# A change to a kernel

A Trainium2 kernel in raw Bass. Each change is traced through the code before it is run; then its result is given, and at the end why.

## The inputs

From the reference program:

~~~python
D_MODEL = 1024
BATCH = 1
SEQ = 1024
DEPTH = 2
DEC_BATCH = 1
DEC_SEQ = 64
PAST_LEN = 1024
CHUNK = 64
Q_BLOCK = 128
FOX_HEADS = 8
FOX_HD = 64
FOX_W = FOX_HEADS * FOX_HD
FOX_SCALE = FOX_HD ** -0.5
SWA_HEADS = 8
SWA_KV_HEADS = 2
SWA_GROUP = SWA_HEADS // SWA_KV_HEADS
SWA_HD = 64
SWA_W = SWA_HEADS * SWA_HD
SWA_KV_W = SWA_KV_HEADS * SWA_HD
SWA_SCALE = SWA_HD ** -0.5
SWA_WINDOW = 128
SWA_BACK_CHUNKS = SWA_WINDOW // CHUNK
SWA_KEEP = SWA_WINDOW
MIX_W = FOX_W + SWA_W
IN_SPLITS = (FOX_W, 2 * FOX_W, 3 * FOX_W, 3 * FOX_W + FOX_HEADS, 3 * FOX_W + FOX_HEADS + SWA_W, 3 * FOX_W + FOX_HEADS + SWA_W + SWA_KV_W)
IN_COLS = 3 * FOX_W + FOX_HEADS + SWA_W + 2 * SWA_KV_W
N_MEM = 256
MEM_HEADS = 4
MEM_HD = 128
MEM_W = MEM_HEADS * MEM_HD
MEM_SCALE = MEM_HD ** -0.5
D_FF = 2816
CONV_W = 3
ROPE_THETA = 10000.0
EPS = 1e-6
NEG = -1e30
kernel_name = 'hymba_fox_swa_sink_convglu_stream_step'
~~~

The reference program's inputs, by name, type and shape:

~~~text
x_prompt: float32 [1, 1024, 1024]
x_sample: float32 [1, 64, 1024]
mem_prompt: float32 [1, 256, 1024]
cache_fox_k: float32 [2, 1, 1024, 8, 64]
cache_fox_v: float32 [2, 1, 1024, 8, 64]
cache_fox_logf: float32 [2, 1, 1024, 8]
cache_swa_k: float32 [2, 1, 128, 2, 64]
cache_swa_v: float32 [2, 1, 128, 2, 64]
cache_mem_k: float32 [2, 1, 256, 4, 128]
cache_mem_v: float32 [2, 1, 256, 4, 128]
state_conv: float32 [2, 1, 2, 2816]
ln_mix: float32 [2, 1024]
w_in: float32 [2, 1024, 2312]
b_f: float32 [2, 8]
swa_sinks: float32 [2, 8]
w_out: float32 [2, 1024, 1024]
ln_mem: float32 [2, 1024]
ln_memtok: float32 [2, 1024]
w_mq: float32 [2, 1024, 512]
w_mk: float32 [2, 1024, 512]
w_mv: float32 [2, 1024, 512]
w_mo: float32 [2, 512, 1024]
ln_ffn: float32 [2, 1024]
w_up: float32 [2, 1024, 5632]
w_conv: float32 [2, 3, 2816]
b_conv: float32 [2, 2816]
w_down: float32 [2, 2816, 1024]
ln_final: float32 [1024]
~~~

## The kernel

This version passes the check below. Parts that the changes do not touch are left out, as marked.

~~~python
from contextlib import ExitStack, contextmanager
import numpy as np
import concourse.bass as bass
from concourse import mybir
F32 = mybir.dt.float32
F32R = mybir.dt.float32r
ACT = mybir.ActivationFunctionType
ALU = mybir.AluOpType
ds = bass.ds
DEPTH, D, SEQ, DEC, PAST = 2, 1024, 1024, 64, 1024
T = SEQ + DEC
KT = D // 128
FOX_H, HD = 8, 64
SWA_H, SWA_KV = 8, 2
PAIRS = FOX_H // 2
MEM, MEM_H = 256, 4
FF = 2816
FT = FF // 128
NB = SEQ // 128
KEEP = 128
EPS = 1e-6
NEG = -1e30
CH = [(0, 384), (384, 768), (768, T)]
# ... lines 24 to 45 left out
    def at(self, kind, more=0, scale=1):
        value = self.n[kind] * scale + more
        for turn, per in self.loops:
            if per[kind]:
                value = turn * (per[kind] * scale) + value
        return value
# ... lines 52 to 65 left out
    def add(self, kind, k=1):
        self.n[kind] += k
# ... lines 68 to 74 left out
    before = dict(place.n)
# ... lines 76 to 78 left out
    place.n = dict(before)
# ... lines 80 to 83 left out
    place.n = {k: before[k] + turns * per[k] for k in before}
# ... lines 85 to 92 left out
def slab_places():
    where, at = {}, [0]
    def put(key, n):
        where[key] = [at[0] + j for j in range(n)]
        at[0] += n
    put("f", 2)
    for p in range(PAIRS):
        if p % 2 == 0:
            put(("k", p), 2)
            put(("q", p), 2)
        put(("ck", p), 2)
        put(("v", p), 2)
        put(("cv", p), 2)
        if p % 2 == 0:
# ... lines 107 to 113 stand in the diff
    for p in range(PAIRS):
        put(("win", p), 1)
# ... lines 116 to 122 stand in the diff
        put(("mv", m), 2)
    put(("mq", 0), 2)
    for m in range(MEM_H):
        put(("mem", m), 1)
        if m < MEM_H - 1:
# ... lines 128 to 136 left out
    put(("down", FT // 2 - 1), 4)
    assert at[0] + 2 == N_SLABS
    return where
def slab_order():
    order = ["f", ("k", 0), ("q", 0), ("v", 0)]
# ... lines 142 to 155 stand in the diff
        order += [(part, f) for f in (2 * g, 2 * g + 1) for part in ("gate", "val")]
        if g:
            order.append(("down", g - 1))
    order.append(("down", FT // 2 - 1))
    return order
# ... lines 161 to 166 left out
def encoder_step(nc, xT, memT, slabs, layer_c, final_c, clogf, swa_tail_k, swa_tail_v,
                 o_y, o_fk, o_fv, o_lf, o_sk, o_sv, o_mk, o_mv, o_cv, o_tk, o_tv):
    ctx = ExitStack()
    with ctx:
        def sem(name):
            return ctx.enter_context(nc.semaphore(name))
        at = [(nc.sbuf_base + 31) // 32 * 32]
        def here(name, shape, dt, offset):
            return nc.alloc_sbuf_tensor_at(name, shape, dt, offset=offset)
# ... lines 176 to 182 left out
        HH, HL = (sb(n, [128, KT, T], F32R) for n in ("HH", "HL"))
# ... lines 184 to 206 left out
        RC = sb("RC", [128, 3, 2])
        QSH, QSL = (sb(n, [128, 128], F32R) for n in ("QSH", "QSL"))
        U0 = at[0]
        QH, QL = (sb(n, [128, T], F32R) for n in ("QH", "QL"))
        KH0, VH0 = at[0], at[0] + 2 * 4 * T
        KH, KL = (sb(n, [128, T], F32R) for n in ("KH", "KL"))
        VH, VL = (sb(n, [128, 9 * 128], F32R) for n in ("VH", "VL"))
        T32 = sb("T32", [128, T])
        XR0 = at[0]
        XR = sb("XR", [128, 3, T])
        PR0 = at[0]
        PR = sb("PR", [128, 3, T])
        PT0 = at[0]
# ... lines 220 to 223 left out
        SQ = [here(f"SQ{i}", [128, T], F32, o) for i, o in enumerate((PR0, PR0 + 4 * T, PR0 + 8 * T, PT0 + 4 * T, XR0 + 8 * T))]
        SQS = len(SQ)
        SQ_MO = [here(f"SQM{i}", [128, T], F32, o)[:] for i, o in enumerate((KH0, KH0 + 4 * T, VH0, VH0 + 4 * 1152))] + [SQ[4][:]]
        SQ = [t[:] for t in SQ]
# ... lines 228 to 230 left out
        assert 4 * N_C8 <= 8 * T and XR0 + 4 * KT * MEM <= PR0
        causal = here("causal", [128, 128], F32, VH0)
        tail_mask = here("tail_mask", [128, DEC], F32, VH0 + 4 * 128)
        FZ = here("FZ", [8, T], F32, KH0)
        FA = here("FA", [8, T], F32, KH0 + 4 * T)
# ... lines 236 to 241 stand in the diff
        MH = here("MH", [128, KT, MEM], F32R, HH0 + MEM_AT)
        ML = here("ML", [128, KT, MEM], F32R, HH0 + 4 * T * KT + MEM_AT)
        PW = here("PW", [128, 3, 512], F32, PR0)
        RX = here("RX", [128, T], F32, PR0 + 4 * 1536)
        QLS, MQLS = (here(n, [128, T], F32, o)[:] for n, o in (("QLS", U0 + 4 * T), ("MQLS", XR0 + 4 * T)))
        GXH, GXL = here("GXH", [128, T], F32R, XR0 - 4 * T), here("GXL", [128, T], F32R, PR0 + 4 * 1536)
        MQH, MQL = (here(n, [128, T], F32R, XR0 + 4 * T * i) for i, n in enumerate(("MQH", "MQL")))
        QUERIES = [(QH, QL), (MQH, MQL)]
        G1H, G1L = (here(n, [128, 2, T], F32R, U0 + i * 8 * T) for i, n in enumerate(("G1H", "G1L")))
        GP = here("GP", [128, 2, T + 4], F32, U0 + 16 * T)
# ... lines 252 to 257 left out
        PS = ctx.enter_context(nc.psum_tensor("PS", [128, 8 * 512], F32))
# ... lines 259 to 270 left out
        x_in = [sem(f"x_in{i}") for i in range(KT)]
        ident_in, const_in, mem_in, const_ok, memset_ok = (sem(n) for n in ("ident_in", "const_in", "mem_in", "const_ok", "memset_ok"))
        raw_in = [sem(f"raw_in{i}") for i in range(4)]
        w_hi, w_ready, w_used = sem("w_hi"), sem("w_ready"), sem("w_used")
        full = [sem("full0"), sem("full1")]
        free = [sem("free0"), sem("free1")]
        third_free = sem("third_free")
        part_full = sem("part_full")
        g_full, g_free = sem("g_full"), sem("g_free")
        hi_done = sem("hi_done")
        act_self, dve_self = sem("act_self"), sem("dve_self")
        e_ready = sem("e_ready")
        p_ready = sem("p_ready")
        p_used = sem("p_used")
        pt_used = sem("pt_used")
        o_full, o_free = sem("o_full"), sem("o_free")
        t32_out = sem("t32_out")
        sq_ready, sq_used = sem("sq_ready"), sem("sq_used")
        msq_ready, msq_used, mstat_ready, rm_ready = (sem(n) for n in ("msq_ready", "msq_used", "mstat_ready", "rm_ready"))
# ... lines 290 to 297 stand in the diff
        k32_out = sem("k32_out")
        y_ready = sem("y_ready")
        block = ctx.enter_context(nc.Block())
        def bank(i):
# ... lines 302 to 305 left out
        def over_tile(place, op, last_reader=False):
            s = place.bank_set()
            for src, a, b in parts(s):
                ins = op(src, a, b)
                if last_reader:
                    ins.then_inc(third_free if a == 768 else free[s], 1)
# ... lines 312 to 314 left out
        def tile_parts(key, out):
            return [("tile", key, c, out) for c in range(len(CH))]
        def down_parts(key, rows):
            return [("down", key, m, c, rows) for m in range(KT) for c in range(len(CH))]
        def memory_parts():
            return [("memory", part, m) for part in ("mk", "mv") for m in range(MEM_H)]
        def quanta(part):
            return 2 if part[0] == "down" else KT
        def spread(parts, slots):
            out = [[], [], []]
            whole, part = parts[:-1], parts[-1]
            for gap, p in zip(slots, whole):
                out[gap].append((p, quanta(p), True))
            rest = slots[len(whole):]
            for j, gap in enumerate(rest):
                n = quanta(part) * (j + 1) // len(rest) - quanta(part) * j // len(rest)
                out[gap].append((part, n, j == len(rest) - 1))
            return out
        def fox_fill(pair):
            n = 13
            key, query = (("k", pair + 1), ("q", pair + 1)) if pair < PAIRS - 1 else ("wk", ("wq", 0))
            k, q = tile_parts(key, "T32"), tile_parts(query, "QL")
            fill = {n - 1: spread(k[:2], (0, 1, 2)), n: spread(k[2:] + q[:2], (0, 1, 2)), n + 1: spread(q[2:], (0, 1, 2))}
            if pair:
# ... lines 339 to 349 stand in the diff
            fill = {c - 1: spread(third[c:c + 1], (0, 1, 2)) for c in range(len(CH))}
            fill |= {c + 7: spread(fourth[c:c + 1], (0, 1, 2)) for c in range(len(CH))}
            return fill | {m + 13: spread(d[3 * m:3 * m + 3], (0, 1, 2)) for m in range(KT)}
        def ended(fill, s, gap):
# ... lines 354 to 363 left out
        def with_rows(steps, rows):
            for k, st in enumerate(steps):
                st["rows"], st["first"] = rows, k == 0
            return steps
        def fox_steps(pair):
            steps = []
            order = []
# ... lines 371 to 389 left out
            tiles = [(j * 128, 128) for j in range(PAST // 128)]
            steps.insert(0, dict(kind="fox_s", pair=pair, width=PAST + DEC, heads=1,
                              pieces=[("set", 0, 0, PAST, XR[:, 2, 0:PAST], big, None),
                                      ("group", 0, PAST, DEC, XR[:, 2, PAST:T], NM1, None)],
# ... lines 394 to 400 stand in the diff
                n = 128 if i == 0 else 256
                steps.append(dict(kind="swa", i=i, pair=pair, width=512, heads=2,
                                  pieces=[("set", 512 * h, 256 * h, n, band[:, 256 - n:256],
                                           NSK[:, 2 * pair + h:2 * pair + h + 1], 2 * pair + h) for h in range(2)],
                                  groups=[[(256 * h + 128 * j, 128) for j in range(n // 128) for h in range(2)]],
                                  plan=both(n // 128, max(0, i - 1)),
                                  outs=[(kv, 64, 128 * h, 64 * h, i * 128, 128) for h in range(2)], scale=FOX_SCALE))
            steps.insert(0, dict(kind="swa_s", pair=pair, width=KEEP + DEC, heads=1,
                              pieces=[("set", 0, 0, KEEP + DEC, zero[:].to_broadcast([128, KEEP + DEC]),
# ... lines 410 to 416 stand in the diff
            steps = [dict(kind="mem", i=i, head=head, width=2 * MEM, heads=2,
                          pieces=[("set", 512 * h, MEM * h, MEM, zero[:].to_broadcast([128, MEM]), big, None) for h in range(2)],
                          groups=[[(MEM * h + 128 * j, 128) for j in range(MEM // 128) for h in range(2)]],
                          plan=both(MEM // 128, head * 2),
# ... lines 421 to 426 left out
        V_GROUPS = [[0, 1, 2], [3, 4], [5, 6], [7, 8]]
# ... lines 428 to 433 left out
        def _(sp):
# ... lines 435 to 447 left out
            sp.dma_start(MR[:, :, :], memT).then_inc(mem_in, 16)
# ... lines 449 to 477 left out
        def _(pe0):
# ... lines 479 to 485 left out
            def mm(pe, *a, **k):
                ins = pe.matmul(*a, **k)
# ... lines 488 to 501 left out
            def at(s, c):
                return THIRD if c == 2 else s * 1024 + c * 512
# ... lines 504 to 516 left out
            def done(s):
                signal(full[s], now=True)
                filled = free[s], place.set_count(2)
# ... lines 520 to 532 left out
            def project(pe, key, xh, xl, chunks, fresh=None):
                s = claim(pe)
                for half in range(2):
                    slot = slab(pe, key)
                    for ks in ((0, 1), (2,), (3,)):
                        steps = []
                        for k in ks:
                            kt = half * 4 + k
                            if fresh is not None and k == ks[-1]:
                                pe.wait_ge(h_ready, place.at("ntile", fresh + kt + 1))
                            steps.append([(w[:, slot, k * 128:(k + 1) * 128], x[:, kt, :])
                                          for w, x in ((WH, xh), (WH, xl), (WL, xh))])
                        products(pe, s, steps, chunks, kt == 1, kt == KT - 1)
                    if half == 0:
                        signal(w_used, now=True)
                filled = done(s)
                signal(w_used)
                return filled
# ... lines 551 to 574 left out
            def down(pe, rows, keys):
                slots = None
                for m in range(KT):
                    s = claim(pe)
                    if m % 4 == 0:
                        slots = slab_pair(pe, keys[m // 4])
                    steps = [[(w[:, slots[r], (m % 4) * 128:(m % 4 + 1) * 128], x)
                              for w, x in ((WH, rows[r][0]), (WH, rows[r][1]), (WL, rows[r][0]))] for r in range(2)]
                    if m % 4 < 3:
                        products(pe, s, steps, CH, True, True)
                    else:
                        products(pe, s, steps[:1], CH, True, False)
                        signal(w_used, now=True)
                        products(pe, s, steps[1:], CH, False, True)
                    done(s)
                    if m % 4 == 3:
                        signal(w_used)
# ... lines 592 to 674 left out
            def value_tiles(pe, src, tiles_of, rows_of, filled):
                pe.wait_ge(*filled)
                for tiles in tiles_of:
                    wait_apart(pe, const_ok, 5, [(g_free, place.at("group", 1))])
                    b = 6 + place.n["group"] % 2
                    for j, tile in enumerate(tiles):
                        rows = rows_of(tile)
# ... lines 682 to 685 left out
            def value_hook(pe, filled):
                value_tiles(pe, T32, V_GROUPS, own_values, filled)
                held_groups[:] = [place.at("group", 2)] * len(held_groups)
            def scores(pe, st):
                s = claim(pe)
                o = s * 1024
                def product(out, width, lh, ll, rh, rl, mask=None):
                    for a, b, last in ((lh, rh, False), (lh, rl, False), (ll, rh, True)):
                        for c in range(0, width, 512):
                            e = min(width, c + 512)
                            mm(pe, PS[:, out + c:out + e], a, b[:, c:e], start=(a is lh and b is rh),
                               stop=last and not (mask is not None and e == width))
                    if mask is not None:
                        n = mask.shape[1]
                        mm(pe, PS[:, out + width - n:out + width], ident_r[:], mask[:], start=False, stop=True)
# ... lines 701 to 705 left out
                elif st["kind"] == "fox_s":
                    slots = slab_pair(pe, ("ck", st["pair"]))
                    for j in range(2):
                        product(o + 512 * j, 512, QSH[:], QSL[:], WH[:, slots[j], :], WL[:, slots[j], :])
# ... lines 710 to 724 stand in the diff
                    for b in range(2):
                        r = slice((2 * i + b) * 128, (2 * i + b + 1) * 128)
                        product(o + 512 * b, MEM, qh[:, r], ql[:, r], KH[:, h * MEM:(h + 1) * MEM], KL[:, h * MEM:(h + 1) * MEM])
                else:
                    slot = slab(pe, ("mem", st["head"]))
                    st["slot"] = slot
                    qh, ql = QUERIES[st["head"] % 2]
# ... lines 732 to 741 left out
            def transposes(pe, st, s):
                pe.wait_ge(p_ready, place.at("step", s + 1))
# ... lines 744 to 797 left out
            def attention(pe, steps, fill, hooks):
# ... lines 799 to 819 left out
            def own_values(tile):
                return 128 if tile < NB else DEC
            def layer(pe, l):
# ... lines 823 to 826 left out
                own = project(pe, ("v", 0), HH, HL, CH)
                for pair in range(PAIRS):
                    if pair == 0:
                        hooks = {0: lambda: value_hook(pe, own)}
                        if l == 0:
                            hooks[1] = lambda: mem_stat(pe)
# ... lines 833 to 851 stand in the diff
                attention(pe, mem_steps(), mem_fill(), {})
                pe.wait_ge(o_free, place.at("step", 1))
                down(pe, MEM_ROWS[2:], [("mo", 1, 0), ("mo", 1, 1)])
                def up(pe, f, fresh=None):
# ... lines 856 to 891 left out
        def _(act0):
# ... lines 893 to 895 left out
            def copy(act, out, in_):
                return act.activation(out, in_, ACT.Copy)
            def wait_own(act, ins):
                ins.then_inc(act_self, 1)
                place.add("self")
                act.wait_ge(act_self, place.at("self"))
            def hi(act, pieces):
                for out, in_ in pieces:
                    ins = copy(act, out, in_)
                ins.then_inc(hi_done, 1)
            def filled(act):
                wait_read(act, place)
                place.add("use")
                place.add("third")
            def parts_filled(act):
                act.wait_ge(third_free, place.at("third", 1))
# ... lines 912 to 919 left out
            def value_groups(act, groups, rows_of, first=0):
                for tiles in groups:
                    areas = group_areas([(0, rows_of(t)) for t in tiles])
                    group_hi(act, areas, VH[:, (first + tiles[0]) * 128:])
# ... lines 924 to 954 left out
            def memory_tile(act, kt):
                if kt == 0:
                    act.wait_ge(mem_in, place.at("layer", 32, 16))
                act.activation(MH[:, kt, :], MR[:, kt, :], ACT.Copy, scale=LC[0][:, C_TOK + kt:C_TOK + kt + 1]).then_inc(hi_done, 1)
            def attention(act, steps, fill, before, hooks):
# ... lines 960 to 966 left out
                for s in range(n + 3):
# ... lines 968 to 977 left out
                    if s < n:
# ... lines 979 to 984 left out
                        for h, (a, b) in enumerate(step_areas(st)):
# ... lines 986 to 990 left out
                            ins = act.activation(p, p, ACT.Exp,
                                                 bias=NM[:, s % 3, h:h + 1], scale=-1.0, accum_out=SM[:, s % 3, h:h + 1])
                        ins.then_inc(e_ready, 1)
                    if s >= 3:
                        act.wait_ge(o_full, place.at("step", s - 2))
# ... lines 996 to 1005 left out
            def down(act, gains=None, last=False, squares=SQ):
                for m in range(KT):
                    if gains is not None or last:
                        wait_read(act, place)
                        residual(act, m, gains, squares)
                    place.add("use")
# ... lines 1012 to 1021 stand in the diff
            for kt in range(KT):
                act0.wait_ge(x_in[kt], 16)
                residual(act0, kt, LC[0][:, C_MIX:C_MIX + KT], SQ)
            split_sums(act0)
            def layer(act, l):
# ... lines 1027 to 1037 left out
                act.wait_ge(lf_ready, place.at("layer", 1))
                act.dma_start(o_lf[l], FL[:]).then_inc(lf_out, 16)
                act.wait_ge(c_ready, place.at("layer", 1))
                act.dma_start(decays, C8[:]).then_inc(c_stored, 16)
                def biases(pair):
                    wait_all_read(act, place)
                    act.wait_ge(c_stored, place.at("layer", 16, 16))
                    act.wait_ge(lf_out, place.at("layer", 16, 16))
                    for h in range(2):
                        row = decays[pair * 2 + h:pair * 2 + h + 1, :]
                        act.dma_start(XR[:, h, 0:SEQ], row[:, 0:SEQ].to_broadcast([128, SEQ])).then_inc(bias_in, 16)
                        act.dma_start(XR[64 * h:64 * h + 64, 2, :], row[:, SEQ:N_C8].to_broadcast([64, T])).then_inc(bias_in, 16)
# ... lines 1050 to 1053 left out
                def trig():
                    wait_all_read(act, place)
                    act.dma_start(XR[:, 0, :], cos_t).then_inc(trig_in, 16)
                    act.dma_start(XR[:, 1, :], sin_t).then_inc(trig_in, 16)
# ... lines 1058 to 1065 left out
                for pair in range(PAIRS):
                    def own_values():
# ... lines 1068 to 1076 left out
                    hooks = {2: own_values} if pair else {0: own_values}
# ... lines 1078 to 1080 left out
                        hooks |= {n - 1: lambda: biases(pair + 1), n: lambda: keys(pair + 1, parts_filled)}
                        before[n + 2] = next_queries
                    else:
                        hooks[n - 1] = trig
                    attention(act, fox_steps(pair), fox_fill(pair), before, hooks)
# ... lines 1086 to 1131 stand in the diff
                                  src[:, 0:MEM_H * MEM].rearrange("p (h n) -> p h n", h=MEM_H)).then_inc(t32_out, 16)
                    place.add("store")
                hi(act, [(KH[:, 0:MEM_H * MEM], T32[:, 0:MEM_H * MEM])])
                value_groups(act, MEMORY_GROUPS, lambda t: 128)
                act.wait_ge(t32_out, place.at("store", 16, 16))
# ... lines 1137 to 1147 left out
                act.wait_ge(co_out, place.at("layer", 16, 16))
                act.wait_ge(t32_out, place.at("store", 16, 16))
                def gates(act, f, g):
                    for r in range(2):
                        act.wait_ge(conv_done, place.at("glu", r + 1))
                        copy(act, GP[:, r, SEQ + 2:SEQ + 4], LC[0][:, ds((f + r) * 2 + C_STATE, 2)]).then_inc(gate_ready, 1)
                        wait_read(act, place)
                        copy(act, CO[:, ds((f + r) * 4, 2)], GP[:, r, SEQ:SEQ + 2])
                        copy(act, CO[:, ds((f + r) * 4 + 2, 2)], GP[:, r, T + 2:T + 4]).then_inc(co_taken, 1)
# ... lines 1157 to 1184 left out
        def _(dve0):
# ... lines 1186 to 1204 left out
            def wait_own(dve, ins):
                ins.then_inc(dve_self, 1)
                place.add("self")
                dve.wait_ge(dve_self, place.at("self"))
            def lo(dve, pieces):
                dve.wait_ge(hi_done, place.at("hi", 1))
                place.add("hi")
                for out, in_, high in pieces:
                    ins = dve.tensor_tensor(out, in_, high.bitcast(F32), ALU.subtract)
                return ins
            def fill(dve, out, stored=True):
                if stored:
                    dve.wait_ge(t32_out, place.at("store", 16, 16))
                wait_full(dve, place)
                over_tile(place, lambda src, a, b: dve.tensor_tensor(like(out, a, b), src, like(R, a, b), ALU.mult),
                          last_reader=True)
                place.add("use")
            def part_out(dve, part):
                dve.wait_ge(part_full, place.at("part", 1))
                place.add("part")
                if part[0] == "tile":
                    _, _, c, out = part
                    a, b = CH[c]
                    if out == "T32":
                        dve.wait_ge(t32_out, place.at("store", 16, 16))
                    dve.tensor_tensor({"T32": T32[:], "QL": QLS}[out][:, a:b], PS[:, THIRD:THIRD + b - a], R[:, a:b], ALU.mult)\
# ... lines 1231 to 1235 left out
                else:
                    _, kind, m = part
                    if kind == "mk":
                        dve.wait_ge(t32_out, place.at("store", 16, 16))
# ... lines 1240 to 1245 left out
                    .then_inc(g_free, 1)
                place.add("group")
            def value_groups(dve, groups, rows_of, first=0):
                for tiles in groups:
# ... lines 1250 to 1258 stand in the diff
                ins.then_inc(attn_ready, 1)
                place.add("attn")
            def residual_lo(dve, m, gains):
                dve.wait_ge(hi_done, place.at("hi", 1))
                place.add("hi")
                dve.scalar_tensor_tensor(HL[:, m, :], XT[:, m, :], gains[:, m:m + 1], HH[:, m, :].bitcast(F32),
                                         ALU.mult, ALU.subtract).then_inc(h_ready, 1)
# ... lines 1266 to 1271 left out
            def split_sums(dve):
                lo(dve, [(SL[:], ACC[:], SH[:])]).then_inc(stat_ready, 1)
# ... lines 1274 to 1276 left out
            def memory_sums(dve):
# ... lines 1278 to 1282 left out
                lo(dve, [(MSL, MACC[:], MSH)]).then_inc(mstat_ready, 1)
            def memory_lo(dve, kt):
                dve.wait_ge(hi_done, place.at("hi", 1))
                place.add("hi")
                dve.scalar_tensor_tensor(ML[:, kt, :], MR[:, kt, :], LC[0][:, C_TOK + kt:C_TOK + kt + 1],
                                         MH[:, kt, :].bitcast(F32), ALU.mult, ALU.subtract).then_inc(h_ready, 1)
            def attention(dve, steps, fill, before, hooks):
# ... lines 1290 to 1293 left out
                def norm(j):
# ... lines 1295 to 1300 left out
                    for i, (a, b) in enumerate(step_areas(st)):
                        p = probs(st, k, a, b)
                        ins = dve.tensor_scalar(p, p, RC[:, k, i:i + 1], None, ALU.mult)
# ... lines 1304 to 1308 left out
                for s in range(n + 3):
                    if s < n:
# ... lines 1311 to 1320 left out
                        for j, (where, c, p, m, bias, start, _) in enumerate(st["pieces"]):
                            if where == "set":
                                src, sig = PS[:, o + c:o + c + m], free[place.bank_set()]
                            else:
# ... lines 1325 to 1327 left out
                                src, sig = PS[:, g:g + m], g_free
# ... lines 1329 to 1331 left out
                            ins = dve.tensor_tensor_reduce(probs(st, s % 3, p, p + m), src, bias, -st["scale"], start[:],
# ... lines 1333 to 1349 left out
                    if s >= 3:
                        high, low = steps[s - 3]["rows"]
                        lo(dve, [(low[g:g + k, t:t + m], PS[p:p + k, OUTS + c:OUTS + c + m], high[g:g + k, t:t + m])
                                 for p, k, c, g, t, m in steps[s - 3]["outs"]]).then_inc(o_free, 1)
# ... lines 1354 to 1359 left out
            def down(dve, gains=None, last=False, squares=SQ, between={}):
                for m in range(KT):
                    wait_full(dve, place)
                    over_tile(place, lambda src, a, b: dve.tensor_tensor(like(XT[:, m, :], a, b), src,
                                                                         like(XT[:, m, :], a, b), ALU.add), last_reader=True)
                    place.add("use")
                    if gains is not None and m >= 1:
                        residual_lo(dve, m - 1, gains)
                        if m in (4, 5):
                            add_squares(dve, m - 3, m - 3, squares)
                    if m in between:
                        between[m]()
                    if last and m >= 2:
                        add_squares(dve, m - 1, m - 1)
                if gains is not None:
                    residual_lo(dve, KT - 1, gains)
                    add_squares(dve, 3, KT - 1, squares)
                if last:
# ... lines 1378 to 1391 stand in the diff
            for kt in range(KT):
                dve0.wait_ge(x_in[kt], 16)
                residual_lo(dve0, kt, LC[0][:, C_MIX:C_MIX + KT])
                if kt > 1:
# ... lines 1396 to 1399 left out
            def layer(dve, l):
# ... lines 1401 to 1406 left out
                wait_own(dve, dve.tensor_scalar(NSK[:], LC[0][:, C_SINK:C_STATE], -1.0, None, ALU.mult))
                dve.wait_ge(ln_done, place.at("layer", 1))
                dve.scalar_tensor_tensor(FL[:], FZ[:], 0.0, FA[:], ALU.min, ALU.subtract).then_inc(lf_ready, 1)
                dve.wait_ge(lf_ready, place.at("layer", 1))
                dve.wait_ge(clf_in, place.at("layer", 16, 16))
                dve.tensor_tensor_scan(C8[:, 0:SEQ], one[0:8, :].to_broadcast([8, SEQ]), FL[:, 0:SEQ], 0.0, ALU.mult, ALU.add)
                wait_own(dve, dve.tensor_tensor_scan(C8[:, SEQ:SEQ + PAST], one[0:8, :].to_broadcast([8, PAST]), CLF[:], 0.0,
                                                     ALU.mult, ALU.add))
                wait_own(dve, dve.tensor_tensor_scan(C8[:, SEQ + PAST:N_C8], one[0:8, :].to_broadcast([8, DEC]), FL[:, SEQ:T],
                                                     C8[:, SEQ + PAST - 1:SEQ + PAST], ALU.mult, ALU.add))
                dve.tensor_scalar(C8[:], C8[:], -1.0 / FOX_SCALE, None, ALU.mult).then_inc(c_ready, 1)
                def keys():
                    wait_own(dve, lo(dve, [(KL[:], T32[:], KH[:])]))
                    place.add("store")
                def queries():
                    wait_own(dve, lo(dve, [(QL[:], QLS, QH[:])]))
                    sample_queries(dve)
                def own_values():
# ... lines 1425 to 1433 left out
                for pair in range(PAIRS):
                    n = len(fox_steps(pair))
                    before = {2: lambda: place.add("store")} if pair else {}
                    hooks = {2: own_values} if pair else {0: own_values}
                    if l == 0 and pair == 0:
                        hooks[2] = lambda: place.add("use")
                    if pair < PAIRS - 1:
                        hooks[n] = keys
                        before[n + 2] = queries
# ... lines 1443 to 1478 stand in the diff
                down(dve, LC[0][:, C_MEM:C_MEM + KT])
                await_rms(dve)
                def memory_queries(head):
                    lo(dve, [(QUERIES[head % 2][1][:], QUERY_STAGE[head], QUERIES[head % 2][0][:])]).then_inc(attn_ready, 1)
# ... lines 1483 to 1490 left out
                for r in range(2):
                    ins = dve.memset(GP[:, r, 0:2], 0.0)
                wait_own(dve, ins)
                await_rms(dve)
                def gates(dve, f, g):
                    for r in range(2):
# ... lines 1497 to 1503 left out
                        dve.tensor_tensor(GP[:, r, 2:770].rearrange("p (c n) -> p c n", c=2), parts(s)[1][0],
                                          like(R, 0, 768), ALU.mult).then_inc(free[s], 1)
# ... lines 1506 to 1548 left out
def _layer_slabs(x, l):
    w_in = x["w_in"][l]
    fox = FOX_H * HD
# ... lines 1552 to 1569 left out
    def window_queries(p):
        return [_in_blocks(w_in[:, s0 + p * 128:s0 + (p + 1) * 128])] if p < PAIRS else []
# ... lines 1572 to 1574 left out
        kt = sk[:, p // 2].T
# ... lines 1576 to 1587 left out
        mk, mv = x["cache_mem_k"][l, 0, :, m], x["cache_mem_v"][l, 0, :, m]
# ... lines 1589 to 1615 left out
    c.append(np.repeat(sinks.reshape(PAIRS, 2).T, 64, axis=0))
# ... lines 1617 to 1667 left out
~~~

## The check

Each version is built for the chip and then run in the instruction-level simulator with its race detector on. The run must end, and the outputs must be finite and agree with the reference within bounds. A version can fail by a data race, a semaphore race, a deadlock, NaN or inf, wrong values, a read of memory that it has not written, or a refusal by the build. The simulator fills memory that was never written with NaN and refuses most reads of bytes that still belong to an earlier tile. The race detector takes semaphore waits and drains, with what follows from them, as order. Queue order serves between TensorE's matmuls and transposes, except in the row-tile case below; on another engine it does not order a compute instruction's write after an earlier compute instruction's read, whatever the distance. It also counts as data races, when nothing orders them, two engines on one PSUM bank and 32-partition quadrant, reads included; two matmuls from different row tiles of one tiling mode into one bank and quadrant; and two Pool instructions in which different Q7 cores both read or both write the same 16 partitions, the cores being counted from each operand's start partition. A wait on an engine's compute instruction covers its earlier compute instructions. Most reads of SBUF or PSUM bytes last written under another tensor's name are refused, padding included.

## Change 1, to the kernel above

~~~diff
--- before.py
+++ after.py
@@ -107,7 +107,8 @@
             put(("k", p + 1), 2)
             put(("q", p + 1), 2)
         else:
-            put(("out", p // 2), 4)
+            put(("out", p // 2, 0), 2)
+            put(("out", p // 2, 1), 2)
     put("wk", 2)
     put(("wq", 0), 2)
     put("wv", 2)
@@ -116,7 +117,8 @@
         if p < PAIRS - 1:
             put(("wq", p + 1), 2)
         if p % 2:
-            put(("out", 2 + p // 2), 4)
+            put(("out", 2 + p // 2, 0), 2)
+            put(("out", 2 + p // 2, 1), 2)
     for m in range(MEM_H):
         put(("mk", m), 2)
     for m in range(MEM_H):
@@ -142,14 +144,11 @@
     for p in range(PAIRS):
         order += [("ck", p), ("v", p), ("cv", p)] if p else [("ck", p), ("cv", p)]
         order += [("k", p + 1), ("q", p + 1)] if p < PAIRS - 1 else ["wk", ("wq", 0)]
-        if p % 2:
-            order.append(("out", p // 2))
-    order.append("wv")
-    for p in range(PAIRS):
-        order += [("wq", p + 1), ("win", p)] if p < PAIRS - 1 else [("win", p)]
         if p == 1:
-            order.append(("out", 2))
-    order += [("mk", m) for m in range(MEM_H)] + [("mv", m) for m in range(MEM_H)] + [("out", 3)]
+            order += [("out", 0, 0), ("out", 0, 1)]
+    order += [("wq", 1), ("wq", 2), "wv", ("wq", 3), ("win", 0), ("out", 1, 0), ("out", 1, 1), ("win", 1)]
+    order += [("mk", m) for m in range(MEM_H)] + [("mv", 0), ("win", 2), ("mv", 1), ("mv", 2), ("mv", 3)]
+    order += [("out", 2, 0), ("win", 3), ("out", 2, 1), ("out", 3, 0), ("out", 3, 1)]
     order += [("mq", 0), ("mq", 1), ("mq", 2), ("mem", 0), ("mem", 1), ("mq", 3), ("mem", 2), ("mo", 0, 0), ("mem", 3),
               ("mo", 0, 1), ("mo", 1, 0), ("mo", 1, 1)]
     for g in range(FT // 2):
@@ -236,6 +235,12 @@
         FL = here("FL", [8, T], F32, VH0)
         CLF = here("CLF", [8, PAST], F32, VH0 + 4 * 1152)
         C8 = here("C8", [8, N_C8], F32, PR0)
+        RXB = here("RXB", [128, T], F32, VH0)
+        STAGES = [here(f"ST{i}", [128, T], F32, o)[:] for i, o in enumerate((PR0, PT0, XR0 + 8 * T))]
+        KSH, KSL = (here(n, [128, 2, DEC], F32R, PR0 + 4 * (1536 + T) + 4 * i * 2 * DEC) for i, n in enumerate(("KSH", "KSL")))
+        XKH, XKL = HH[:, 0, :], HL[:, 0, :]
+        WINDOW_Q = [(QH[:], QL[:])] + [(HH[:, p, :], HL[:, p, :]) for p in range(1, PAIRS)]
+        WINDOW_ROWS = [(HH[:, p, :], HL[:, p, :]) for p in (4, 5)]
         G_ROWS = [(G0H[:, r, :], G0L[:, r, :]) for r in range(2)]
         MR = here("MR", [128, KT, MEM], F32, XR0)
         MEM_AT = 4 * T * (KT - MEM_TILES)
@@ -290,8 +295,9 @@
         stat_ready, stat_done, rms_ready, attn_ready = (sem(n) for n in ("stat_ready", "stat_done", "rms_ready", "attn_ready"))
         h_ready = sem("h_ready")
         lc_in, clf_in, ln_done, lf_ready, c_ready, c_stored, lf_out = (sem(n) for n in ("lc_in", "clf_in", "ln_done", "lf_ready", "c_ready", "c_stored", "lf_out"))
-        bias_in, trig_in, swap_in, roped = sem("bias_in"), sem("trig_in"), sem("swap_in"), sem("roped")
+        bias_in, trig_in, swap_in, roped = sem("bias_in"), sem("trig_in"), [sem("swap_in0"), sem("swap_in1")], sem("roped")
         co_taken = sem("co_taken")
+        low_keys, keys_ready = sem("low_keys"), sem("keys_ready")
         gate_ready, conv_done, silu_done, glu_ready = sem("gate_ready"), sem("conv_done"), sem("silu_done"), sem("glu_ready")
         co_out = sem("co_out")
         out_done = sem("out_done")
@@ -339,11 +345,15 @@
                 v = tile_parts(("v", pair), "T32")
                 fill |= {-1: spread(v[:1], (1, 2)), 0: spread(v[1:2], (0, 1, 2)), 1: spread(v[2:], (0, 1, 2))}
             return fill
-        def swa_fill(pair):
-            if pair < PAIRS - 1:
-                q = tile_parts(("wq", pair + 1), "T32")
-                return {s: spread(q[s + 1:s + 2], (0, 1, 2)) for s in range(-1, 2)}
-            return {4 + j: spread([part], (0, 1, 2)) for j, part in enumerate(memory_parts())}
+        def swa_fill():
+            fox, own = down_parts(("out", 1), G_ROWS), down_parts(("out", 2), WINDOW_ROWS)
+            memory = memory_parts()
+            fill = {s: spread(fox[2 * s + 2:2 * s + 4], (1, 2) if s < 0 else (0, 1, 2)) for s in range(-1, 11)}
+            fill |= {13 + j: spread(memory[j:j + 1], (0, 1, 2)) for j in range(4)}
+            fill |= {17 + j: [[(memory[4], 2, j == 3)], [], []] for j in range(4)}
+            fill |= {22 + j: spread(memory[5 + j:6 + j], (0, 1, 2)) for j in range(3)}
+            fill |= {25 + j: spread(own[3 * j:3 * j + 3], (0, 1, 2)) for j in range(4)}
+            return fill | {29 + j: spread(own[12 + 2 * j:14 + 2 * j], (0, 1, 2)) for j in range(6)}
         def mem_fill():
             third, fourth = (tile_parts(("mq", head), "T32") for head in (2, 3))
             d = down_parts(("mo", 0), G_ROWS)
@@ -394,7 +404,10 @@
                               groups=[tiles[0:4], tiles[4:8], [(PAST, DEC)]],
                               outs=[(64 * h, 64, 64 * h, 64 * h, SEQ, DEC) for h in range(2)], scale=FOX_SCALE))
             return with_rows(steps, G_ROWS[pair % 2])
-        def swa_steps(pair):
+        def swa_steps():
+            rows = WINDOW_ROWS + G_ROWS
+            return [st for pair in range(PAIRS) for st in with_rows(pair_steps(pair), rows[pair])]
+        def pair_steps(pair):
             steps = []
             kv = 64 * (pair // 2)
             for i in range(NB):
@@ -410,7 +423,7 @@
                                        NSK[:, SWA_H + pair:SWA_H + pair + 1], SWA_H + pair)],
                               groups=[[(0, 128), (128, DEC)]],
                               outs=[(kv, 64, 64 * h, 64 * h, SEQ, DEC) for h in range(2)], scale=FOX_SCALE))
-            return with_rows(steps, G_ROWS[pair % 2])
+            return steps
         def mem_steps():
             return [st for head in range(MEM_H) for st in with_rows(head_steps(head), MEM_ROWS[head])]
         def head_steps(head):
@@ -710,15 +723,20 @@
                 elif st["kind"] == "swa":
                     i = st["i"]
                     a = max(0, i - 1) * 128
+                    qh, ql = WINDOW_Q[st["pair"]]
+                    pe.wait_ge(keys_ready, place.at("layer", 2, 2))
                     for h in range(2):
                         r = slice(64 * h, 64 * h + 64)
-                        product(o + 512 * h, (i + 1) * 128 - a, QH[r, i * 128:(i + 1) * 128], QL[r, i * 128:(i + 1) * 128],
-                                KH[r, a:(i + 1) * 128], KL[r, a:(i + 1) * 128])
+                        kh, kl = (KH, KL) if h == st["pair"] // 2 else (XKH, XKL)
+                        product(o + 512 * h, (i + 1) * 128 - a, qh[r, i * 128:(i + 1) * 128], ql[r, i * 128:(i + 1) * 128],
+                                kh[r, a:(i + 1) * 128], kl[r, a:(i + 1) * 128])
                 elif st["kind"] == "swa_s":
                     slot = slab(pe, ("win", st["pair"]))
                     st["slot"] = slot
                     product(o, KEEP, QSH[:], QSL[:], WH[:, slot, 0:KEEP], WL[:, slot, 0:KEEP])
-                    product(o + KEEP, DEC, QSH[:], QSL[:], KH[:, SEQ:T], KL[:, SEQ:T])
+                    kv = st["pair"] // 2
+                    pe.wait_ge(keys_ready, place.at("layer", 1, 2))
+                    product(o + KEEP, DEC, QSH[:], QSL[:], KSH[:, kv, :], KSL[:, kv, :])
                 elif st["kind"] == "mem":
                     i, h = st["i"], st["head"]
                     qh, ql = QUERIES[h % 2]
@@ -833,19 +851,19 @@
                     else:
                         hooks = {2: lambda: value_hook(pe, (third_free, place.at("third", 1)))}
                     attention(pe, fox_steps(pair), fox_fill(pair), hooks)
-                    if pair % 2:
-                        pe.wait_ge(o_free, place.at("step", 1))
-                        down(pe, G_ROWS, [("out", pair // 2)] * 2)
-                own = project(pe, "wv", HH, HL, CH)
-                for pair in range(PAIRS):
-                    attention(pe, swa_steps(pair), swa_fill(pair), {} if pair else {-1: lambda: value_hook(pe, own)})
                     if pair == 1:
                         pe.wait_ge(o_free, place.at("step", 1))
-                        down(pe, G_ROWS, [("out", 2)] * 2)
+                        down(pe, G_ROWS, [("out", 0, 0), ("out", 0, 1)])
+                project(pe, ("wq", 1), HH, HL, CH)
+                project(pe, ("wq", 2), HH, HL, CH)
+                own = project(pe, "wv", HH, HL, CH)
+                project(pe, ("wq", 3), HH, HL, CH)
+                pe.wait_ge(o_free, place.at("step", 1))
+                attention(pe, swa_steps(), swa_fill(), {-1: lambda: value_hook(pe, own)})
                 place.add("ntile", KT)
                 value_tiles(pe, RX, MEMORY_GROUPS, lambda tile: 128, (third_free, place.at("third", 1)))
                 pe.wait_ge(o_free, place.at("step", 1))
-                down(pe, G_ROWS, [("out", 3)] * 2)
+                down(pe, G_ROWS, [("out", 3, 0), ("out", 3, 1)])
                 project(pe, ("mq", 0), HH, HL, CH, fresh=0)
                 place.add("ntile", KT)
                 project_late(pe, ("mq", 1))
@@ -1012,10 +1030,10 @@
                     place.add("third")
                 if gains is not None or last:
                     split_sums(act)
-            def rope_swap(act, base, quarters=range(4)):
-                for g in quarters:
+            def rope_swap(act, base, k):
+                for g in range(4):
                     p, w = 32 * g, 32 * (g ^ 1)
-                    act.dma_start(RX[p:p + 32, :], base[w:w + 32, :]).then_inc(swap_in, 16)
+                    act.dma_start((RX, RXB)[k][p:p + 32, :], base[w:w + 32, :]).then_inc(swap_in[k], 16)
             LC = [LCS[:, 0, :]]
             act0.wait_ge(lc_in, 16)
             act0.wait_ge(memset_ok, 4)
@@ -1086,46 +1104,46 @@
                     if pair == 1:
                         down(act)
                 parts_filled(act)
-                rope_swap(act, T32)
-                place.add("rope")
-                act.wait_ge(roped, place.at("rope"))
+                rope_swap(act, T32, 0)
+                rope_swap(act, QLS, 1)
+                act.wait_ge(roped, place.at("rope", 1))
                 act.dma_start(o_sk[l], XR[:, 2, SEQ - KEEP:T]).then_inc(k32_out, 16)
-                def window_keys(pair):
-                    act.wait_ge(t32_out, place.at("store", 16, 16))
-                    act.wait_ge(roped, place.at("rope"))
-                    g = 64 * (pair // 2)
-                    copy(act, T32[0:64, :], XR[g:g + 64, 2, :])
-                    wait_own(act, copy(act, T32[64:128, :], XR[g:g + 64, 2, :]))
-                    hi(act, [(KH[:], T32[:])])
-                def window_queries(pair):
-                    if pair % 2 == 0 and pair:
-                        window_keys(pair)
-                    act.wait_ge(roped, place.at("rope"))
-                    hi(act, [(QH[:], RX[:])])
-                    if pair == PAIRS - 1:
-                        act.wait_ge(k32_out, place.at("layer", 16, 16))
-                        act.dma_start(MR[:, :, :], memT).then_inc(mem_in, 16)
-                rope_swap(act, QLS)
-                window_keys(0)
-                place.add("rope")
-                window_queries(0)
-                down(act)
+                hi(act, [(KH[:], XR[:, 2, :])])
+                act.wait_ge(roped, place.at("rope", 2))
+                hi(act, [(QH[:], QLS)])
+                filled(act)
+                rope_swap(act, STAGES[0], 0)
+                filled(act)
+                rope_swap(act, STAGES[1], 1)
+                act.wait_ge(low_keys, place.at("layer", 1))
+                for own, src in ((KSH, KH), (KSL, KL)):
+                    for h in range(2):
+                        for kv in range(2):
+                            ins = copy(act, own[64 * h:64 * h + 64, kv, :], src[64 * kv:64 * kv + 64, SEQ:T])
+                ins.then_inc(keys_ready, 1)
                 filled(act)
                 store_t32(act, o_sv[l], SEQ - KEEP, T)
-                def next_base():
-                    parts_filled(act)
-                    place.add("rope")
-                    rope_swap(act, T32, (0, 1))
-                for pair in range(PAIRS):
-                    if pair < PAIRS - 1:
-                        hooks = {2: next_base, 3: lambda: rope_swap(act, T32, (2, 3)), NB: lambda: window_queries(pair + 1)}
-                    else:
-                        hooks = {s: lambda s=s: [memory_tile(act, kt) for kt in (2 * s, 2 * s + 1)] for s in range(KT // 2)}
-                    if pair == 0:
-                        hooks[-1] = lambda: value_groups(act, V_GROUPS, lambda t: 128 if t < NB else DEC)
-                    attention(act, swa_steps(pair), swa_fill(pair), {}, hooks)
-                    if pair == 1:
-                        down(act)
+                def window_queries(p):
+                    act.wait_ge(roped, place.at("rope", 2 + p))
+                    hi(act, [(WINDOW_Q[p][0], STAGES[p - 1])])
+                filled(act)
+                window_queries(1)
+                window_queries(2)
+                for out, src in ((XKH, KH), (XKL, KL)):
+                    for h in range(2):
+                        ins = copy(act, out[64 * h:64 * h + 64], src[64 - 64 * h:128 - 64 * h, :])
+                ins.then_inc(keys_ready, 1)
+                def memory_tokens():
+                    act.wait_ge(k32_out, place.at("layer", 16, 16))
+                    act.dma_start(MR[:, :, :], memT).then_inc(mem_in, 16)
+                def memory_tiles(kt):
+                    memory_tile(act, kt)
+                    memory_tile(act, kt + 1)
+                hooks = {-1: lambda: value_groups(act, V_GROUPS, lambda t: 128 if t < NB else DEC),
+                         0: lambda: rope_swap(act, STAGES[2], 0), 5: lambda: window_queries(3), 6: memory_tokens}
+                hooks |= {9 + j: lambda j=j: memory_tiles(2 * j) for j in range(KT // 2)}
+                attention(act, swa_steps(), swa_fill(), {}, hooks)
+                place.add("rope", PAIRS + 1)
                 parts_filled(act)
                 for out, src in ((o_mk, T32), (o_mv, RX)):
                     act.dma_start(out[l * MEM_H:(l + 1) * MEM_H].rearrange("h p n -> p h n"),
@@ -1250,9 +1268,9 @@
                     areas = group_areas([(0, rows_of(t)) for t in tiles])
                     c = (first + tiles[0]) * 128
                     group_lo(dve, areas, VL[:, c:], VH[:, c:])
-            def sample_queries(dve):
+            def sample_queries(dve, high=QH, low=QL):
                 wait_all_read(dve, place)
-                for out, src in ((QSH, QH), (QSL, QL)):
+                for out, src in ((QSH, high), (QSL, low)):
                     for h in range(2):
                         r = slice(64 * h, 64 * h + 64)
                         ins = dve.tensor_copy(out[r, r], src[r, SEQ:T].bitcast(F32))
@@ -1378,14 +1396,13 @@
                     add_squares(dve, KT - 1, KT - 1)
                 if gains is not None or last:
                     split_sums(dve)
-            def rope_product(dve, out, table):
+            def rope(dve, base, k, nth, out):
+                swapped = (RX, RXB)[k]
                 dve.wait_ge(trig_in, place.at("layer", 32, 32))
-                dve.wait_ge(swap_in, place.at("rope", 64, 64))
-                dve.tensor_tensor(out, out, XR[:, table, :], ALU.mult).then_inc(dve_self, 1)
-                place.add("self")
-            def rope_sum(dve, out, base):
-                dve.wait_ge(dve_self, place.at("self"))
-                dve.tensor_tensor(out, RX[:], base, ALU.add).then_inc(roped, 1)
+                dve.wait_ge(swap_in[k], place.at("layer", 64 * (nth + 1), 64 * (3 - k)))
+                dve.tensor_tensor(base, base, XR[:, 0, :], ALU.mult)
+                wait_own(dve, dve.tensor_tensor(swapped[:], swapped[:], XR[:, 1, :], ALU.mult))
+                dve.tensor_tensor(out, swapped[:], base, ALU.add).then_inc(roped, 1)
                 place.add("rope")
             LC = [LCS[:, 0, :]]
             dve0.wait_ge(lc_in, 16)
@@ -1443,36 +1460,33 @@
                     attention(dve, fox_steps(pair), fox_fill(pair), before, hooks)
                     if pair == 1:
                         down(dve)
-                def turn_keys():
-                    rope_product(dve, T32[:], 0)
-                    rope_product(dve, RX[:], 1)
-                    rope_sum(dve, XR[:, 2, :], T32[:])
-                def window_keys():
-                    wait_own(dve, lo(dve, [(KL[:], T32[:], KH[:])]))
-                def turn_queries():
-                    rope_product(dve, QLS, 0)
-                    rope_product(dve, RX[:], 1)
-                    rope_sum(dve, RX[:], QLS)
-                def window_queries(pair):
-                    if pair % 2 == 0 and pair:
-                        window_keys()
-                    dve.wait_ge(roped, place.at("rope"))
-                    wait_own(dve, lo(dve, [(QL[:], RX[:], QH[:])]))
-                    sample_queries(dve)
-                down(dve, between={0: turn_keys, 2: window_keys, 3: turn_queries, 4: lambda: window_queries(0)})
+                def low_queries(p):
+                    dve.wait_ge(roped, place.at("layer", 2 + p, PAIRS + 1))
+                    high, low = WINDOW_Q[p]
+                    return lo(dve, [(low, STAGES[p - 1], high)])
+                rope(dve, T32[:], 0, 0, XR[:, 2, :])
+                rope(dve, QLS, 1, 0, QLS)
+                lo(dve, [(KL[:], XR[:, 2, :], KH[:])]).then_inc(low_keys, 1)
+                wait_own(dve, lo(dve, [(QL[:], QLS, QH[:])]))
+                sample_queries(dve, *WINDOW_Q[0])
+                fill(dve, STAGES[0], stored=False)
+                rope(dve, STAGES[0], 0, 1, STAGES[0])
+                fill(dve, STAGES[1], stored=False)
+                rope(dve, STAGES[1], 1, 1, STAGES[1])
                 fill(dve, T32)
                 place.add("store")
-                for pair in range(PAIRS):
-                    if pair < PAIRS - 1:
-                        hooks = {4: lambda: rope_product(dve, T32[:], 0), 5: lambda: rope_product(dve, RX[:], 1),
-                                 6: lambda: rope_sum(dve, RX[:], T32[:]), NB: lambda: window_queries(pair + 1)}
-                    else:
-                        hooks = {s: lambda s=s: [memory_lo(dve, kt) for kt in (2 * s, 2 * s + 1)] for s in range(KT // 2)}
-                    if pair == 0:
-                        hooks[-1] = own_values
-                    attention(dve, swa_steps(pair), swa_fill(pair), {}, hooks)
-                    if pair == 1:
-                        down(dve)
+                dve.wait_ge(k32_out, place.at("layer", 16, 16))
+                fill(dve, STAGES[2], stored=False)
+                low_queries(1)
+                wait_own(dve, low_queries(2))
+                def memory_tiles(kt):
+                    memory_lo(dve, kt)
+                    memory_lo(dve, kt + 1)
+                hooks = {s: lambda p=j + 1: sample_queries(dve, *WINDOW_Q[p]) for j, s in enumerate((3, 13, 22))}
+                hooks |= {4: lambda: rope(dve, STAGES[2], 0, 2, STAGES[2]), 5: lambda: low_queries(3)}
+                hooks |= {9 + j: lambda j=j: memory_tiles(2 * j) for j in range(KT // 2)}
+                hooks[-1] = own_values
+                attention(dve, swa_steps(), swa_fill(), {}, hooks)
                 place.add("store", 2)
                 wait_own(dve, lo(dve, [(KL[:, 0:MEM_H * MEM], T32[:, 0:MEM_H * MEM], KH[:, 0:MEM_H * MEM])]))
                 value_groups(dve, MEMORY_GROUPS, lambda t: 128)
~~~

### Trace

1. Hunks in order.
- `slab_places`: `("out", g)` of 4 slabs becomes `("out", g, 0)` and `("out", g, 1)` of 2.
- `slab_order`: new stream order after fox pair 3.
- New aliases: RXB (VH0), STAGES (PR0, PT0, XR0+8T), KSH/KSL (PR tail), XKH/XKL (HH/HL tile 0), WINDOW_Q (tiles 1-3), WINDOW_ROWS (tiles 4, 5).
- Semaphores: `swap_in` is now two; `low_keys` and `keys_ready` are new.
- `swa_fill`, `swa_steps`: one 36-step attention, with out 1, memory and out 2 as third-tile parts.
- PE scores: keys from KH or XKH, KSH for the sample step.
- PE layer: projects wq1, wq2, wv, wq3, then one attention.
- ACT and DVE: rope of queries 1 and 2 moved ahead of the attention, and hooks renumbered.

2. Bytes, with 4T = 4352. PR spans 13056. STAGES[0] covers 0..4352, PW 0..6144, RX 6144..10496, KSH 10496..11008 and KSL ..11520. RX and KSH touch without overlap. RXB needs 4352 of VH's 4608. STAGES[2] is exactly `XR[:, 2, :]` at 8704, while MR ends at 8192. MH/ML need 8192 bytes, hence tiles 6 and 7 if MEM_TILES is 2 (its line is left out), clear of tiles 0-5.

3. Rope of keys and query 0. Does RXB overwrite VH still in use? ACT's attention loop waits `o_full` for every step before leaving, so PE's VH reads are over. DVE waits `swap_in[k]` before touching the base, `wait_own` covers both products, then the sum increments `roped`. Waits per layer for k=0 are 64, 128, 192 with stride 192; for k=1 they are 64, 128 with stride 128. Four DMAs of 16 make 64, and the uses are T32, ST0, ST2 and QLS, ST1. The numbers fit. RX and RXB are refilled only after ACT has `roped` at 2, so DVE has finished with both.

4. Same-engine read after write on DVE: `lo(KL, XR2, KH)` follows the rope sum, which has no `wait_own` of its own. It waits `hi_done`, which ACT raises after `roped` 1. The QL subtraction is closed the same way by `roped` 2. QL overlays QLS with the same element addresses, and ACT's reading of QLS is closed by that `hi_done`.

5. STAGES[2] fill destroys the roped keys. Readers are the o_sk DMA, ACT's KH copy and DVE's KL subtraction. `dve.wait_ge(k32_out, ...)` closes the first, `hi_done` the second, and `wait_own` on QL the third, since a wait on an engine's compute instruction covers its earlier compute instructions.

6. HH is overwritten with queries and swapped keys. PE reads HH through wq3. ACT's fourth `filled` follows DVE's fill from wq3, which needs PE's completion; only then do `window_queries(1)` and the XKH copies run. DVE writes HL after its own fourth fill. Fill order ST0, ST1, T32, ST2 matches PE's wq1, wq2, wv, wq3.

7. Key halves. XKH[0:64] = KH[64:128] and XKH[64:128] = KH[0:64]. For pair 0, h=0 takes KH rows 0:64 and h=1 takes XKH rows 64:128, both kv 0. For pair 3, h=0 takes XKH rows 0:64 and h=1 KH rows 64:128, both kv 1. KSH holds kv in both halves. `keys_ready` is raised twice per layer; the sample step waits 2l+1 and window steps 2l+2. ACT waits `low_keys` before reading KL, which also proves KH complete. ACT reads fp32-sized elements across 64-partition starts, as 64-row halves; no page forbids it. Whether the builder objects to an F32R source on an ACT copy is not printed.

8. Stages against the attention's writes. PR is first written by DVE in step 0. ACT's ST0 read is closed by `hi_done` in `low_queries(1)`, DVE's own by `wait_own(low_queries(2))`. PT is written later, after p_ready has passed from DVE, and ACT's own ST1 read has been acknowledged through `hi_done`. VH is written at hook -1, after `roped` 4, so RXB is free.

9. Steps: 9 per pair, starting at 0, 9, 18, 27. `sample_queries` runs at 3, 13, 22: after steps 0, 9, 18 read QSH, before 9, 18, 27. Its body starts with `wait_all_read` and ends with `attn_ready`. Does PE wait for it inside one attention? The wait is in a left-out line; `with_rows` still marks `first` for each pair, as `mem_steps` does per head. HL[:, 3] from hook 5 is read at 22, with many semaphore round trips between.

10. Third query. ACT hook 0 swaps ST2, DVE hook 4 ropes, ACT hook 5 waits `roped` 5, DVE hook 5 subtracts. The MR DMA over the cos/sin tables is at ACT hook 6, after `roped` 5, so the tables are no longer read. Memory tiles 9-12 on both engines precede the parts at 13. The hi/lo order is identical on both sides. `roped` totals 5 a layer, equal to `PAIRS + 1`.

11. Fill counts. Out 1: 12 steps by 2 = 24. mk: 4. mv0: four gaps of 2 quanta = 8. mv1-3 at 22-24. Out 2: 4·3 + 6·2 = 24, ending at step 34 of 36. G_ROWS are read by out 1 through 10 and overwritten from pair 2, step 18; PE waits `o_free` before the first part. WINDOW_ROWS are complete at step 17's output, before part 25.

12. Slab order. Fox order `ck, v` with fill slots (1, 2) at -1 shows scores(0) between gaps 0 and 1. Hence win 0 precedes out 1 0. Out 1 1 starts at part 12, s=5; scores(9) falls in s=8, so win 1 follows. mv0 claims at s=17 gap 0 and win 2 right after. Out 2 0 at 25, win 3 at 26, out 2 1 at 29: matches.

13. Are releases in order too? Out 1 1 ends at s=10 while win 1 serves step 9: offset t+1, exactly that of mo 0 0 (ends 16) against mem 3 (step 15). Out 2 0 ends at 28 against step 27, the same. mv0 ends at s=20 gap 0 against step 18, offset t+2 but only gap 0. The place of the outputs inside the iteration is left out, so this one rests on unseen lines and cannot be called a fault.

14. T32 and stores: the wv fill waits `t32_out`, then `store` goes up on both engines; mk parts wait again at 13. RX for mv is written from s=20, after its last rope read at hook 4.

15. Weighing: no printed line gives a fault. The riskiest access is DVE's fill of STAGES[2] over the roped keys, closed by the `k32_out` wait with `hi_done` and `wait_own`. Residual doubt lies in the mv0/win 2 release and the F32R copies. The forecast is that the version passes.

Verdict before the run: it passes the check (chance of passing: 77 in 100).

### Result

The version passed the check. It also gave the right result on a Trainium2 chip.

## Why change 1 passed

A near version failed with a data race:

~~~text
RaceCondition: Single-core race (core 0)
WRITE(HH_50) without proper synchronization with prior op READ(HH_50) which is PE instruction #3081, but this WRITE is only synchronized with PE instructions through #3076.
Prior Instruction I-7252 :  PE Matmult out=[dt.float32@PS_set:[[4096, 128], [1, 384]]] in=[dt.float32r@HH_50_set:[[8704, 128], [1, 384]], dt.float32r@WL_54_set:[[2048, 128], [1, 128]]] start_tensor_calc=False stop_tensor_calc=False tile_size=(128, 128) tile_position=(0, 0) 
[cut]
~~~

From that version to this one (the hunks that bear on the fault; 2 others are left out):

~~~diff
--- before.py
+++ after.py
@@ -147,5 +147,5 @@
         if p == 1:
             order += [("out", 0, 0), ("out", 0, 1)]
-    order += [("wq", 1), ("wq", 2), ("wq", 3), "wv", ("win", 0), ("out", 1, 0), ("out", 1, 1), ("win", 1)]
+    order += [("wq", 1), ("wq", 2), "wv", ("wq", 3), ("win", 0), ("out", 1, 0), ("out", 1, 1), ("win", 1)]
     order += [("mk", m) for m in range(MEM_H)] + [("mv", 0), ("win", 2), ("mv", 1), ("mv", 2), ("mv", 3)]
     order += [("out", 2, 0), ("win", 3), ("out", 2, 1), ("out", 3, 0), ("out", 3, 1)]
@@ -237,5 +237,5 @@
         C8 = here("C8", [8, N_C8], F32, PR0)
         RXB = here("RXB", [128, T], F32, VH0)
-        STAGES = [here(f"ST{i}", [128, T], F32, o)[:] for i, o in enumerate((PR0, PT0, PT0 + 4 * T))]
+        STAGES = [here(f"ST{i}", [128, T], F32, o)[:] for i, o in enumerate((PR0, PT0, XR0 + 8 * T))]
         KSH, KSL = (here(n, [128, 2, DEC], F32R, PR0 + 4 * (1536 + T) + 4 * i * 2 * DEC) for i, n in enumerate(("KSH", "KSL")))
         XKH, XKL = HH[:, 0, :], HL[:, 0, :]
@@ -853,9 +855,9 @@
                         pe.wait_ge(o_free, place.at("step", 1))
                         down(pe, G_ROWS, [("out", 0, 0), ("out", 0, 1)])
-                for pair in range(1, PAIRS):
-                    project(pe, ("wq", pair), HH, HL, CH)
+                project(pe, ("wq", 1), HH, HL, CH)
+                project(pe, ("wq", 2), HH, HL, CH)
                 own = project(pe, "wv", HH, HL, CH)
+                project(pe, ("wq", 3), HH, HL, CH)
                 pe.wait_ge(o_free, place.at("step", 1))
-                pe.wait_ge(keys_ready, place.at("layer", 1))
                 attention(pe, swa_steps(), swa_fill(), {-1: lambda: value_hook(pe, own)})
                 place.add("ntile", KT)
@@ -1114,26 +1116,33 @@
                 filled(act)
                 rope_swap(act, STAGES[1], 1)
+                act.wait_ge(low_keys, place.at("layer", 1))
+                for own, src in ((KSH, KH), (KSL, KL)):
+                    for h in range(2):
+                        for kv in range(2):
+                            ins = copy(act, own[64 * h:64 * h + 64, kv, :], src[64 * kv:64 * kv + 64, SEQ:T])
+                ins.then_inc(keys_ready, 1)
                 filled(act)
-                act.wait_ge(roped, place.at("rope", 3))
-                rope_swap(act, STAGES[2], 0)
-                act.wait_ge(low_keys, place.at("layer", 1))
-                for out, src, own in ((XKH, KH, KSH), (XKL, KL, KSL)):
-                    for h in range(2):
-                        r, other = slice(64 * h, 64 * h + 64), slice(64 - 64 * h, 128 - 64 * h)
-                        copy(act, out[r], src[other, :])
-                        for kv in range(2):
-                            ins = copy(act, own[r, kv, :], src[64 * kv:64 * kv + 64, SEQ:T])
-                ins.then_inc(keys_ready, 1)
-                for p in range(1, PAIRS):
+                store_t32(act, o_sv[l], SEQ - KEEP, T)
+                def window_queries(p):
                     act.wait_ge(roped, place.at("rope", 2 + p))
                     hi(act, [(WINDOW_Q[p][0], STAGES[p - 1])])
+                filled(act)
+                window_queries(1)
+                window_queries(2)
+                for out, src in ((XKH, KH), (XKL, KL)):
+                    for h in range(2):
+                        ins = copy(act, out[64 * h:64 * h + 64], src[64 - 64 * h:128 - 64 * h, :])
+                ins.then_inc(keys_ready, 1)
+                def memory_tokens():
+                    act.wait_ge(k32_out, place.at("layer", 16, 16))
+                    act.dma_start(MR[:, :, :], memT).then_inc(mem_in, 16)
+                def memory_tiles(kt):
+                    memory_tile(act, kt)
+                    memory_tile(act, kt + 1)
+                hooks = {-1: lambda: value_groups(act, V_GROUPS, lambda t: 128 if t < NB else DEC),
+                         0: lambda: rope_swap(act, STAGES[2], 0), 5: lambda: window_queries(3), 6: memory_tokens}
+                hooks |= {9 + j: lambda j=j: memory_tiles(2 * j) for j in range(KT // 2)}
+                attention(act, swa_steps(), swa_fill(), {}, hooks)
                 place.add("rope", PAIRS + 1)
-                filled(act)
-                store_t32(act, o_sv[l], SEQ - KEEP, T)
-                act.wait_ge(k32_out, place.at("layer", 16, 16))
-                act.dma_start(MR[:, :, :], memT).then_inc(mem_in, 16)
-                hooks = {3 + kt: lambda kt=kt: memory_tile(act, kt) for kt in range(KT)}
-                hooks[-1] = lambda: value_groups(act, V_GROUPS, lambda t: 128 if t < NB else DEC)
-                attention(act, swa_steps(), swa_fill(), {}, hooks)
                 parts_filled(act)
                 for out, src in ((o_mk, T32), (o_mv, RX)):
@@ -1465,14 +1474,16 @@
                 fill(dve, STAGES[1], stored=False)
                 rope(dve, STAGES[1], 1, 1, STAGES[1])
+                fill(dve, T32)
+                place.add("store")
+                dve.wait_ge(k32_out, place.at("layer", 16, 16))
                 fill(dve, STAGES[2], stored=False)
                 low_queries(1)
-                rope(dve, STAGES[2], 0, 2, STAGES[2])
-                low_queries(2)
-                wait_own(dve, low_queries(3))
-                fill(dve, T32)
-                place.add("store")
-                hooks = {3 + kt: lambda kt=kt: memory_lo(dve, kt) for kt in range(KT)}
-                for p in range(1, PAIRS):
-                    hooks[9 * p - 6] = lambda p=p, then=hooks.get(9 * p - 6): [then and then(), sample_queries(dve, *WINDOW_Q[p])]
+                wait_own(dve, low_queries(2))
+                def memory_tiles(kt):
+                    memory_lo(dve, kt)
+                    memory_lo(dve, kt + 1)
+                hooks = {s: lambda p=j + 1: sample_queries(dve, *WINDOW_Q[p]) for j, s in enumerate((3, 13, 22))}
+                hooks |= {4: lambda: rope(dve, STAGES[2], 0, 2, STAGES[2]), 5: lambda: low_queries(3)}
+                hooks |= {9 + j: lambda j=j: memory_tiles(2 * j) for j in range(KT // 2)}
                 hooks[-1] = own_values
                 attention(dve, swa_steps(), swa_fill(), {}, hooks)
~~~

The easiest place to break is the reuse of `HH` and `HL` while projections still read them. `XKH, XKL = HH[:, 0, :], HL[:, 0, :]` and `WINDOW_Q` put swapped keys and window queries there.

In the near version, PE ran `wv` last. ACT's three `filled(act)` calls before the key copies covered only the query projections, and its fourth came after the writes to `HH`. The message reports a WRITE to `HH_50` ordered with PE only through #3076, while #3081 still reads it. That read takes `HH` with `WL` at 384 columns, which fits `project`. The writer is not named; likely it is ACT's `copy(act, out[r], src[other, :])` or the first `hi`, against the `wv` projection.

Now `project(pe, ("wq", 3), HH, HL, CH)` is the last reader. ACT's fourth `filled(act)` precedes `window_queries(1)` and the `XKH` copies, and DVE's `fill(dve, STAGES[2], stored=False)` precedes its writes to `HL`. A wait on PE's last projection covers its earlier reads, by the check's stated rule. Moving the third stage to `XR0 + 8 * T` puts it on the roped keys; `dve.wait_ge(k32_out, ...)`, `hi_done` and `wait_own` protect their readers.

The trace in hindsight. Step 6 decided it: all four projections are consumed before `HH` or `HL` is overwritten, exactly what the near version lacked for `wv`. It takes the meaning of `filled` from `wait_read`, whose body is left out. The final ranking put the `STAGES[2]` fill first instead; that risk is real and was closed soundly, but the near run does not exercise it. Recounted and correct: `swap_in` strides 192 and 128, 24 + 24 `down` parts, `roped` total 5.

The result settles the doubts about the F32R copies across partition halves (step 7), the slab release around `("mv", 0)` and `("win", 2)` (step 13), and the `QSH` refill inside one attention (step 9). Steps 9, 12 and 13 rested partly on left-out lines.

To carry over. When a change stores new data in a buffer that projections read, list every projection of that buffer in PE's order and check that each writing engine waits for the last one, not merely for the one whose result it needs.
